# A change to a kernel

A Trainium2 kernel in Tile. Each change is traced through the code before it is run; then its result is given, and at the end why.

## The inputs

From the reference program:

~~~python
D_MODEL = 1024
BATCH = 1
SEQ = 256
DEPTH = 2
N_A = DEPTH // 2
N_B = DEPTH - N_A
N_DENSE = (DEPTH + 1) // 2
N_MOE = DEPTH // 2
CONV_WIDTH = 3
HEAD_DIM = 64
N_HEADS = D_MODEL // (2 * HEAD_DIM)
V_DIM = 2 * HEAD_DIM
D_FF = 256 * ((8 * D_MODEL // 3 + 255) // 256)
N_EXPERTS = 8
TOP_K = 2
D_FF_EXPERT = 7 * D_MODEL // 2
Q_BLOCK = 128
EPS = 1e-6
kernel_name = "yoco_shortconv_diffattn_moe"
_drawn_inputs = setup_inputs
def setup_inputs(seed: int = 0) -> dict:
    key = jax.random.key(seed)
    ks = jax.random.split(key, 24)
    D = D_MODEL
    f32 = jnp.float32
    def nrm(k, shape, scale):
        return jax.random.normal(k, shape, f32) * scale
    def gain(k, shape):
        return 1.0 + 0.02 * jax.random.normal(k, shape, f32)
    kv_width = 2 * N_HEADS * HEAD_DIM + N_HEADS * V_DIM
    return {
        "x": jax.random.normal(ks[0], (BATCH, SEQ, D), f32),
        "ln_mix": gain(ks[1], (DEPTH, D)),
        "ln_ffn": gain(ks[2], (DEPTH, D)),
        "conv_w_in": nrm(ks[3], (N_A, D, 3 * D), D ** -0.5),
        "conv_w": nrm(ks[4], (N_A, CONV_WIDTH, D), CONV_WIDTH ** -0.5),
        "conv_w_out": nrm(ks[5], (N_A, D, D), D ** -0.5),
        "ln_kv": gain(ks[6], (D,)),
        "w_kv": nrm(ks[7], (D, kv_width), D ** -0.5),
        "k_norm": gain(ks[8], (HEAD_DIM,)),
        "attn_w_q": nrm(ks[9], (N_B, D, 2 * N_HEADS * HEAD_DIM), D ** -0.5),
        "q_norm": gain(ks[10], (N_B, HEAD_DIM)),
        "lam_params": nrm(ks[11], (N_B, 4, HEAD_DIM), 0.1),
        "sub_norm": gain(ks[12], (N_B, V_DIM)),
        "attn_w_o": nrm(ks[13], (N_B, N_HEADS * V_DIM, D), (N_HEADS * V_DIM) ** -0.5),
        "ffn_w_gu": nrm(ks[14], (N_DENSE, D, 2 * D_FF), D ** -0.5),
        "ffn_w_down": nrm(ks[15], (N_DENSE, D_FF, D), D_FF ** -0.5),
        "router_w": nrm(ks[16], (N_MOE, D, N_EXPERTS), D ** -0.5),
        "moe_w_gu": nrm(ks[17], (N_MOE, N_EXPERTS, D, 2 * D_FF_EXPERT), D ** -0.5),
        "moe_w_down": nrm(ks[18], (N_MOE, N_EXPERTS, D_FF_EXPERT, D), D_FF_EXPERT ** -0.5),
    }
def setup_inputs(seed=0):
    import zlib
    import numpy as np
    out = dict(_drawn_inputs(seed))
    spreads = {}
    factors = {'ln_kv': 2.851, 'k_norm': 4.676, 'q_norm': 2.86, 'sub_norm': 3.72}
    for name, (base, spread) in spreads.items():
        noise = np.random.default_rng([zlib.crc32(name.encode()), seed]).standard_normal(out[name].shape)
        drawn = base * np.exp(spread * noise) if base else spread * noise
        out[name] = __import__('jax').numpy.asarray(drawn.astype(out[name].dtype))
    for name, factor in factors.items():
        out[name] = (out[name] * factor).astype(out[name].dtype)
    return out
~~~

## The kernel

This version passes the check below. Parts that the changes do not touch are left out, as marked.

~~~python
import math
from contextlib import ExitStack
from functools import partial
import concourse.bass as bass
import concourse.tile as tile
from concourse import mybir
from concourse._compat import with_exitstack
from concourse.masks import make_identity
F32 = mybir.dt.float32
F32R = mybir.dt.float32r
I32 = mybir.dt.int32
AF = mybir.ActivationFunctionType
ALU = mybir.AluOpType
AX = mybir.AxisListType
PSUM = bass.MemoryType.PSUM
P = 128
EPS = 1e-6
# ... lines 18 to 24 stand in the diff
TURNS = [0, 5, 1, 2, 3, 4, 6, 7]
LIGHT = 5
CONV = [6, 7, 10, 13]
ATTENTION = [
    0, 4, 7, 15, 9, 19.01, 21.01, 27.01, 26, 26.01, 27, 32.01, 32, 34, 39, 41, 42, 44, 49, 46, 46.01, 54, 55, 75.03,
    68, 40, 53.02, 52, 70, 56, 63.01, 56.01, 64, 66.02, 72.01, 71, 75.02, 75.04, 75.05, 75.06, 76, 81.02, 86, 90.01,
    89, 98, 72, 81.01, 92.01, 100, 76.01, 83, 82.01, 93, 92, 98.01, 96.01, 103, 103.01, 105.01, 105, 118, 10, 10.01,
# ... lines 32 to 40 left out
def trunk(ctx: ExitStack, tc: tile.TileContext, x, ln_mix, ln_ffn, conv_w_in, conv_w, conv_w_out,
# ... lines 42 to 44 left out
    D = x.shape[2]
    KD = D // P
    NT = x.shape[1] // P
    NE = moe_w_gu.shape[1]
    FE = moe_w_down.shape[2]
    F = ffn_w_down.shape[1]
    PE, ACT, DVE = mybir.EngineType.PE, mybir.EngineType.Activation, mybir.EngineType.DVE
    LAM_INIT = 0.8 - 0.6 * math.exp(-0.3)
    assert NT == 2 and KD == 8
    const = ctx.enter_context(tc.tile_pool(name="const", bufs=1))
    small = ctx.enter_context(tc.tile_pool(name="small", bufs=4))
# ... lines 56 to 58 left out
    hTp = ctx.enter_context(tc.tile_pool(name="hT", bufs=3))
    pairs = ctx.enter_context(tc.tile_pool(name="pairs", bufs=PAIRS))
    rooms = ctx.enter_context(tc.tile_pool(name="rooms", bufs=ROOMS))
    n_ = [0]
    def nm(s):
        n_[0] += 1
        return f"{s}_{n_[0]}"
    def room(*dims, dt=F32, pool=rooms):
        t = pool.tile([P, 2048], F32, tag="raw", name=nm("room"))
        t = t.bitcast(dt) if dt is not F32 else t
        names = "abc"[:len(dims)]
        spec = f"p ({' '.join(names)}) -> p {' '.join(names)}"
        return t[:, :math.prod(dims)].rearrange(spec, **dict(zip(names, dims)))
# ... lines 72 to 79 left out
    def load(src, pieces=1, pool=None):
        if not isinstance(src, tuple):
            m = src.shape[1] // 2
            src = (src[:, :m], src[:, m:])
        got = []
        for part in src:
# ... lines 86 to 98 left out
    def quarter(v, g, place):
        n, b = len(v), v[0].shape[1]
        hi, lo = place()
        got = [tuple(i[:, j * b:(j + 1) * b] for i in (hi, lo)) for j in range(n)]
# ... lines 103 to 125 left out
    def halves(v, g=None, fine=False, pool=()):
        got = []
# ... lines 128 to 150 left out
    def rows(acc, aT, w, first, last, outer="all", f0=0, at=(), cuts=CUTS):
# ... lines 152 to 166 left out
    xs = [const.tile([P, D], F32, tag=f"x{t}", name=f"x{t}") for t in range(NT)]
# ... lines 168 to 182 left out
    for i, src in ((0, k_norm), (1, q_norm[0])):
# ... lines 184 to 188 left out
    ident = const.tile([P, P], F32, tag="ident", name="ident")
# ... lines 190 to 192 left out
    def turned(rows_, name):
        n = rows_.shape[0]
        got = const.tile([P, n], F32, tag=name, name=name)
# ... lines 196 to 200 left out
    for _ in range(WARM):
# ... lines 202 to 209 left out
        nc.vector.tensor_reduce(ls, lpm, axis=AX.X, op=ALU.add)
# ... lines 211 to 215 left out
    def rstd_of(ss, n, scale, pre=None):
        r = small.tile([P, 16], F32, tag="rstd", name=nm("rstd"), bufs=6)[:, :n]
# ... lines 218 to 220 left out
        nc.gpsimd.tensor_scalar(r, ss, scale, EPS, op0=ALU.mult, op1=ALU.add)
# ... lines 222 to 229 left out
        nc.scalar.activation(hi, ps, AF.Copy, scale=g)
# ... lines 231 to 235 left out
    def new_T():
        return tuple(hTp.tile([P, KD, P], F32R, tag="hT" + i, name=nm("hT" + i)) for i in "hl")
    def untransposed(t):
        return t.rearrange("p k n -> p (k n)")
# ... lines 240 to 244 left out
    class Norm:
        def __init__(self):
            self.hT, self.r = {}, {}
        def half(self, t, b, acc=None):
# ... lines 249 to 252 left out
            pt = bank3()
# ... lines 254 to 259 left out
        def turn(self, t, b, acc=None):
            def run():
                with tc.high_priority():
                    self.half(t, b, acc)
            return run
# ... lines 265 to 275 left out
    nc.sync.dma_start(lp, bass.AP(tensor=lam_params.tensor, offset=lam_params.offset, ap=[[0, P], [64, 4], [1, 64]]))
# ... lines 277 to 280 left out
    def in_tile(c0, at=(), v=None):
# ... lines 282 to 284 left out
    def to_T(src, dst):
        pt = bank3()
# ... lines 287 to 305 left out
    def scaled(ps, i):
        got = [bc_[:, i, t] for t in range(NT)]
# ... lines 308 to 310 left out
    at = [(CONV[0], N.turn(1, 0)), (CONV[1], N.turn(1, 1)), (CONV[2], N.rms(0)), (CONV[3], N.rms(1))]
# ... lines 312 to 325 left out
        at = [(3, conv(h, 0, u)), (6, conv(h, 1, u))]
# ... lines 327 to 333 left out
    def glu_T(a, n, ah, al):
        m = n // P
        pt = bank3()
        for k in range(m):
            nc.tensor.transpose(pt[:, k], a[:, k * P:(k + 1) * P], ident)
        ah, al = (i.rearrange("p (k n) -> p k n", n=P) for i in (ah, al))
# ... lines 340 to 344 left out
    groups = [(f, min(512, F - f)) for f in range(0, F, 512)]
    groups.insert(1, groups.pop())
    pend = None
    for gi, (f, n) in enumerate(groups):
# ... lines 349 to 357 left out
        for t in range(NT):
            a = act_[:, 2 * (gi % 2) + t]
            nc.scalar.activation(a[:, :n], pg[t][:, :n], AF.Silu, scale=N.r[t])
            act.append(a)
        pu = [bank() for _ in range(NT)]
        cols(pu, N.of, halves(load(col_src(ffn_w_gu[0], F + f, n)), g_ffn0))
        for t in range(NT):
            nc.vector.scalar_tensor_tensor(act[t][:, :n], pu[t][:, :n], N.r[t], act[t][:, :n],
                                           op0=ALU.mult, op1=ALU.mult)
        aT = []
        def turn_act(n=n, act=act, aT=aT, gi=gi):
            for t in range(NT):
                aT.append(glu_T(act[t], n, aT_[gi % 2][:, t, 0], aT_[gi % 2][:, t, 1]))
        if pend:
            rows(acc, pend[0], halves(load(row_src(ffn_w_down[0], pend[1], pend[2]))), gi == 1, False,
# ... lines 373 to 377 left out
    rows(acc, pend[0], halves(load(row_src(ffn_w_down[0], pend[1], pend[2]))), False, True, "hh",
         at=[(10, N2.turn(0, 0, acc)), (12, N2.turn(0, 1, acc))])
    N = N2
    places[:] = [[in_split] * 4]
    local = ctx.enter_context(tc.tile_pool(name="local", bufs=2, reuse_waits="tile"))
    misc = room(2, 1024)
    heads = [room(2, 4, NT * P, dt=F32R) for _ in range(3)]
    weights = [None, room(4, 2, NT * P)]
    probs = [None, room(2, 8, P, dt=F32R)]
    values = [room(4, 512, dt=F32R, pool=pairs) for _ in range(2)]
# ... lines 388 to 394 stand in the diff
    class Normed:
        def __init__(self, ps, groups, width, pre):
            self.ps, self.groups, self.width = ps, groups, width
            sq_[0] += 1
            sq = misc[:, 0, sq_[0] % 2 * 512:sq_[0] % 2 * 512 + 512]
            nc.scalar.activation(sq, ps, AF.Square)
            ss = small.tile([P, 8], F32, tag="gss", name=nm("gss"))[:, :groups]
            nc.vector.tensor_reduce(ss, sq.rearrange("p (g w) -> p g w", w=width), axis=AX.X, op=ALU.add)
            self.r = rstd_of(ss, groups, 1.0 / width, pre)
        def scale(self):
            g, w = self.groups, self.width
            self.kn = local.tile([P, 512], F32, tag="act", name=nm("kn"))
            nc.vector.tensor_tensor(self.kn.rearrange("p (g w) -> p g w", w=w),
                                    self.ps.rearrange("p (g w) -> p g w", w=w),
                                    self.r[:, :, None].to_broadcast([P, g, w]), op=ALU.mult)
        def turn(self, g, hi, lo):
            pt = bank3()
            for k in range(4):
                nc.tensor.transpose(pt[:, k], self.kn[:, k * P:(k + 1) * P], ident)
            evac_by(hi, lo, pt, g)
    class Heads:
        def __init__(self, ps, g, room):
            self.ps, self.g, self.n = ps, g, {}
            self.h, self.l = room[:, 0], room[:, 1]
        def norm(self, t):
            def run():
                self.n[t] = Normed(self.ps[t], 8, 64, N.r[t].to_broadcast([P, 8]))
            return run
        def scale(self, t):
            return lambda: self.n[t].scale()
        def turn(self, t):
            s = slice(t * P, (t + 1) * P)
            return lambda: self.n[t].turn(self.g, self.h[:, :, s], self.l[:, :, s])
    def value(ps, t, room):
        return lambda: evac_by(room[:, 2 * t], room[:, 2 * t + 1], ps[t], N.r[t])
    class Softmax:
        def __init__(self, q, k, t):
            self.q, self.k, self.t, self.nk = q, k, t, (t + 1) * P
            self.mx = small.tile([P, 8], F32, tag="mx", name=nm("mx"))
            self.sm = {}
        def scores(self, h0, n):
            q, k, nk = self.q, self.k, self.nk
            qs = slice(self.t * P, (self.t + 1) * P)
            def run():
# ... lines 439 to 444 left out
                for h in range(h0, h0 + n):
                    for c in range(2):
                        s = weights[self.t][:, h, c]
                        nc.vector.tensor_tensor_reduce(
                            out=s, in0=ps[c][:, (h - h0) * nk:(h - h0 + 1) * nk], in1=mask[:, 2 * P - nk:],
                            scale=1.0, scalar=-3.0e38, op0=ALU.add, op1=ALU.max,
# ... lines 451 to 474 left out
        def turn(self):
            n = self.t + 1
            self.ph, self.pl = probs[self.t][:, 0], probs[self.t][:, 1]
            for b in range(n):
                pt = bank3()
                for j in range(4):
                    h, kb = divmod(4 * b + j, n)
                    nc.tensor.transpose(pt[:, j], self.sm[h, 0][:, kb * P:(kb + 1) * P], ident)
                evac(self.ph[:, 4 * b:4 * b + 4], self.pl[:, 4 * b:4 * b + 4], pt)
    mixed = {}
    def mix(sm, v, i):
        def run():
            n = sm.t + 1
            po = bank()
# ... lines 489 to 501 left out
    src = [(w_kv, 0, g_kv), (wq, 0, g_mix1), (w_kv, 512, g_kv), (wq, 512, g_mix1), (w_kv, D, g_kv),
# ... lines 503 to 509 left out
    oT = [new_T() for _ in range(NT)]
    def part(i, j, f):
        return lambda: w_[i][j][f]()
    events = (
        N.turn(1, 0, acc), N.turn(1, 1, acc), N.rms(0), N.rms(1),
        k0.norm(0), k0.norm(1), k0.scale(0), k0.turn(0), k0.scale(1), k0.turn(1),
        q0.norm(0), q0.norm(1), q0.scale(0), q0.turn(0), q0.scale(1), q0.turn(1),
        s00.scores(0, 4), s00.join, s00.combine, s01.scores(0, 2), s01.scores(2, 2), s01.join, s01.combine,
        s00.turn, s01.turn,
        k1.norm(0), k1.norm(1), k1.scale(0), k1.turn(0), k1.scale(1), k1.turn(1),
        q1.norm(0), q1.norm(1), q1.scale(0), q1.turn(0), q1.scale(1), q1.turn(1),
        s10.scores(0, 4), s10.join, s10.combine, s11.scores(0, 2), s11.scores(2, 2), s11.join, s11.combine,
        s10.turn, s11.turn,
# ... lines 523 to 525 left out
        *(part(i, j, f) for i in range(1, 8) for j in range(4) for f in (1, 2)))
# ... lines 527 to 530 left out
                if 16 * i <= p < 16 * i + 16]
    def of_(i):
        return [p for q in w_[i] for p in q[0]]
    chunks = [(f, min(1024, FE - f)) for f in range(0, FE, 1024)]
    ring, ahead = [0], []
    def new_room():
        i = ORDER[ring[0] % len(ORDER)]
# ... lines 538 to 543 stand in the diff
        src = w.rearrange("(k p) (two n) -> k p two n", p=P, two=2)[:, :, :, f:f + n]
        if n == 1024:
            return [[src[k][:, i] for i in range(2)] for k in range(KD)], [src[k] for k in range(KD)]
        return [[src[k + i] for i in range(2)] for k in range(0, KD, 2)], [None] * (KD // 2)
    def down_rooms(w, f, n):
        src = w[f:f + n].rearrange("(r i p) n -> r p i n", p=P, i=2)
        return [[src[r][:, i] for i in range(2)] for r in range(n // 256)], [src[r] for r in range(n // 256)]
    def load_room(parts, both):
        halves_, whole = new_room()
        if both is not None and whole is not None:
            nc.sync.dma_start(whole, both)
        else:
            for h, src in zip(halves_, parts):
                nc.sync.dma_start(h.rearrange("p (a b) -> p a b", a=src.shape[1]) if len(src.shape) == 3 else h, src)
        return halves_
# ... lines 559 to 572 stand in the diff
    numbers = {}
    def weights_of(e):
        if e == 0:
            return moe_w_gu[0, 0], moe_w_down[0, 0]
        return tuple(w[0, bass.ds(numbers[e], 1)].rearrange("o d n -> (o d) n") for w in (moe_w_gu, moe_w_down))
    def all_rooms():
        late_ = []
        for e in range(NE):
            for g, d in expert_rooms(*weights_of(e), e == NE - 1):
# ... lines 582 to 584 left out
        yield from late_
    srcs = all_rooms()
    def fetch(n):
        for _ in range(n):
            ahead.append(load_room(*next(srcs)))
    def next_room():
# ... lines 591 to 599 stand in the diff
    nc.gpsimd.affine_select(tri, ones, pattern=[[1, P]], compare_op=ALU.is_ge, fill=0.0, base=-1,
                            channel_multiplier=-1)
    lower = local.tile([P, NE, NE], F32, tag="lower", name="lower", bufs=1)
    nc.gpsimd.memset(lower, 1.0)
    nc.gpsimd.affine_select(lower, lower, pattern=[[1, NE], [-1, NE]], compare_op=ALU.is_ge, fill=0.0,
                            base=-1, channel_multiplier=0)
    hh = [untransposed(i) for i in new_T()]
    hl = room(NT, D, dt=F32R)
    hl = [hl[:, t] for t in range(NT)]
    hf = [untransposed(i).bitcast(F32) for i in new_T()]
    posm = local.tile([P, NT, NE], F32, tag="posm", name="posm", bufs=1)
    gate = local.tile([P, NT, NE], F32, tag="gate", name="gate", bufs=1)
    class Route:
        def __init__(self, t):
            self.t, self.xg = t, {}
            self.hf = hf[t].rearrange("p (k n) -> p k n", n=P)
# ... lines 616 to 621 stand in the diff
            nc.vector.tensor_mul(self.xg[b], xs[self.t][:, s], g_row[b])
        def high(self, b):
            s = slice(b * 512, b * 512 + 512)
            nc.scalar.activation(hh[self.t][:, s], self.xg[b], AF.Copy)
        def low(self, b):
            s = slice(b * 512, b * 512 + 512)
            nc.vector.tensor_sub(hl[self.t][:, s], self.xg[b], hh[self.t][:, s].bitcast(F32))
        def turn(self, b):
            self.pt = bank3()
            for k in range(4):
                nc.tensor.transpose(self.pt[:, k], xs[self.t][:, (4 * b + k) * P:(4 * b + k + 1) * P], ident)
        def turned(self, b):
            nc.scalar.activation(self.hf[:, 4 * b:4 * b + 4], self.pt, AF.Copy)
        def rms(self):
            for b in range(2):
                nc.scalar.activation(hf[0][:, :512], xs[self.t][:, b * 512:b * 512 + 512], AF.Square,
# ... lines 638 to 643 stand in the diff
            for k in range(4 * b, 4 * b + 4):
                nc.tensor.matmul(self.pl[:, :NE], self.hf[:, k], wr[:, k], start=k == 0, stop=k == KD - 1)
        def choose(self):
            self.lg = pl = small.tile([P, NE], F32, tag="lg", name=nm("lg"))
            nc.vector.tensor_copy(pl, self.pl[:, :NE])
            other = pl[:, None, :].to_broadcast([P, NE, NE])
            own = pl[:, :, None].to_broadcast([P, NE, NE])
            gt = small.tile([P, NE, NE], F32, tag="gt", name=nm("gt"), bufs=2)
            nc.vector.tensor_tensor(gt, other, own, op=ALU.is_gt)
            eq = small.tile([P, NE, NE], F32, tag="eq", name=nm("eq"), bufs=2)
            nc.vector.tensor_tensor(eq, other, own, op=ALU.is_equal)
# ... lines 655 to 657 left out
            nc.vector.tensor_reduce(rank, gt, axis=AX.X, op=ALU.add)
            self.sel = local.tile([P, NE], F32, tag=f"sel{self.t}", name=nm("sel"), bufs=1)
            nc.vector.tensor_scalar(self.sel, rank, 2.0, None, op0=ALU.is_lt)
        def place(self):
            pp = bank()
            for t in range(self.t + 1):
                nc.tensor.matmul(pp[:, :NE], tri if t == self.t else ones, way[t].sel, start=t == 0, stop=t == self.t)
            self.pp = pp
        def placed(self):
            pp = self.pp
            nc.vector.scalar_tensor_tensor(posm[:, self.t], pp[:, :NE], 1.0, self.sel, op0=ALU.add, op1=ALU.mult)
        def gates(self):
            nc.vector.tensor_scalar(self.lg, self.lg, self.rstd, None, op0=ALU.mult)
            mx = small.tile([P, 1], F32, tag="lmx", name=nm("lmx"))
            nc.vector.tensor_reduce(mx, self.lg, axis=AX.X, op=ALU.max, negate=True)
            self.e = small.tile([P, NE], F32, tag="e", name=nm("e"))
            nc.scalar.activation(self.e, self.lg, AF.Exp, bias=mx)
        def gated(self):
# ... lines 676 to 678 left out
            nc.vector.tensor_reduce(es, e, axis=AX.X, op=ALU.add)
            nc.vector.reciprocal(es, es)
            nc.vector.tensor_scalar(gate[:, self.t], e, es, None, op0=ALU.mult)
    way = [Route(t) for t in range(NT)]
    class Gather:
        def __init__(self, pos, banks=None, at_once=4):
            self.pos, self.banks, self.n = pos, banks, at_once
            self.oh, self.ps = [], {}
            self.xe = xe_[0]
# ... lines 688 to 694 stand in the diff
            if t == 0:
                ps = self.banks[b // n % 2] if self.banks else bank("A")
                self.ps[b] = ps[:, :n * SLOTS].rearrange("p (j s) -> p j s", s=SLOTS)
            for j in range(n):
                for i, part in enumerate((hh[t], hl[t])):
                    nc.tensor.matmul(self.ps[b][:, j], part[:, (b + j) * P:(b + j + 1) * P], self.oh[t][:, :SLOTS],
                                     start=t + i + j == 0, stop=t == NT - 1 and i == 1 and j == n - 1)
        def out(self, b):
            if b // self.n % 2:
# ... lines 704 to 738 stand in the diff
    xe_ = [keep[:, i * KD * SLOTS:(i + 1) * KD * SLOTS].rearrange("p (k s) -> p k s", s=SLOTS) for i in range(2)]
    every = keep[:, 2 * KD * SLOTS:2 * KD * SLOTS + GROUPS * P].rearrange("p (g n) -> p g n", n=P)
    twice = keep[:, 15 * P:]
    acc2 = accs()
    with tc.manual_schedule(engines={PE, ACT, DVE}):
        W0, W1 = way
        g0 = Gather(pos_of(0), at_once=AT_ONCE)
# ... lines 746 to 751 left out
        g_row = [local.tile([P, 512], F32, tag="a" + i, name=nm("g_row"), bufs=1) for i in "hl"]
        for b in range(2):
            nc.sync.dma_start(g_row[b], bass.AP(tensor=ln_ffn.tensor, offset=ln_ffn[1].offset + b * 512,
                                                ap=[[0, P], [1, 512]]))
        fetch(12)
        rows(acc2, oT, of_(6), True, False, "hk", 0, at(6))
        def warm(n):
            pw = bank()
            for _ in range(3 if n == 0 else 0):
                nc.tensor.transpose(pw[:, :P], ident, ident)
            for _ in range(n):
                nc.tensor.matmul(pw, hh[0][:, :P], hh[0][:, :512], start=True, stop=True)
        events += sorted(zip(ROUTE, (
            *(partial(f, b) for w in way for f in (w.residual, w.gain, w.high, w.low, w.turn, w.turned, w.products)
              for b in range(2)),
            *(f for w in way for f in (w.rms, w.choose, w.place, w.placed, w.gates, w.gated)),
            *(partial(g0.one_hot, t) for t in range(NT)),
            *(partial(g0.products, b, t) for t in range(NT) for b in range(0, KD, AT_ONCE)),
            *(partial(g0.out, b) for b in range(0, KD, AT_ONCE)),
            *(partial(warm, n) for n in N_WARM))),
            key=lambda e: e[0])
        rows(acc2, oT, of_(7), False, True, "kh", 4, at(7))
        run_at(at(8), 0)
    gu_ = [bank("A") for _ in range(GROUPS)]
    misc_ = [bank("A"), bank("B")]
    acc_ = [bank("B") for _ in range(GROUPS)]
    for g in range(GROUPS):
        nc.gpsimd.tensor_copy(every[:, g].rearrange("p (j s) -> p j s", s=GROUP),
                              ident[:, None, g * GROUP:(g + 1) * GROUP].to_broadcast([P, P // GROUP, GROUP]))
    a_ = [local.tile([P, 512], F32, tag="a" + i, name=nm("a" + i), bufs=1) for i in "hl"]
    aT_e = local.tile([P, 4, GROUPS, 64], F32, tag="aTe", name="aTe", bufs=1)
    H = P // 2
    y_ = untransposed(hTp.tile([P, KD, P], F32R, tag="hTh", name=nm("y"))).bitcast(F32)
    nc.gpsimd.memset(y_[SLOTS:], 0.0)
    nc.gpsimd.memset(a_[1][H:], 0.0)
    def a_of(g):
# ... lines 788 to 797 stand in the diff
            for _ in range(8 * n // 1024):
                r = rooms_of()
                run_at(at, i)
                i += 1
                for k in ([i - 1] if n == 1024 else [2 * i - 2, 2 * i - 1]):
                    for g in self.groups:
                        x = self.xe[:, k, g * GROUP:(g + 1) * GROUP]
                        for j in range(4):
                            if n == 1024:
                                w = r[j // 2][:, j % 2 * h:j % 2 * h + h]
                            else:
                                w = r[k % 2][:, j * h:j * h + h]
                            nc.tensor.matmul(gu_[g][32 * j:32 * j + 32, :h], x, w, start=k == 0, stop=k == KD - 1)
        def act(self, n):
# ... lines 812 to 819 stand in the diff
            w = P * ((len(self.groups) + 1) // 2)
            for b in range(0, m, 2):
                ps = misc_[b // 2].rearrange("p (c s) -> p c s", c=2)
                for c in range(2):
                    for i in range(w // P):
                        nc.tensor.transpose(ps[:, c, i * P:(i + 1) * P], a_[i][:, (b + c) * P:(b + c + 1) * P], ident)
            for b in range(0, m, 2):
                ps = misc_[b // 2].rearrange("p (c s) -> p c s", c=2)
                w = H * len(self.groups)
                dst = aT_e[:, b:b + 2].rearrange("p c g s -> p c (g s)")[:, :, :w]
                if b:
# ... lines 831 to 845 stand in the diff
                r = rooms_of()
                for g in self.groups:
                    for j in range(4):
                        b, c = divmod(2 * i + j % 2, m)
                        nc.tensor.matmul(acc_[g][32 * j:32 * j + 32], aT_e[:, c, g, b * GROUP:(b + 1) * GROUP],
                                         r[j % 2][:, j // 2 * 512:j // 2 * 512 + 512],
                                         start=first and i == 0, stop=last and i == m - 1)
        def take(self, h):
            c = slice(h * 512, h * 512 + 512)
            if h == 0:
                self.y = [untransposed(i) for i in new_T()]
            yh, yl = self.y
            if len(self.groups) < GROUPS:
                for g in self.groups:
                    s, ps = slice(H * g, H * g + H), acc_[g][H * h:H * h + H]
                    evac(yh[s, c], yl[s, c], ps)
                return
            for g in self.groups:
                to = y_[g * GROUP:(g + 1) * GROUP, c]
                nc.scalar.activation(to, acc_[g][64 * h:64 * h + 32], AF.Copy)
                nc.vector.tensor_add(to, acc_[g][64 * h + 32:64 * h + 64], to)
            evac(yh[:, c], yl[:, c], y_[:, c])
        def add(self, h, t):
# ... lines 869 to 876 stand in the diff
            queue.dma_start(out[0, t * P:(t + 1) * P, c:c + n], xs[t][:, c:c + n])
    def groups_of(e):
        return GROUPS if e < 0 or TURNS[e] < LIGHT else GROUPS - 1
    def experts(todo, slots, rooms_of, gates, late=None):
        seq = [(e, i) for e in todo for i in range(len(chunks))]
        pend, later, ex = None, [], {}
        for e, i in seq:
# ... lines 884 to 890 stand in the diff
            if pend:
                pe, pi = pend
                ex[pe].down(chunks[pi][1], rooms_of, pi == 0, pi == len(chunks) - 1)
                if pi == len(chunks) - 1:
                    x = ex.pop(pe)
                    x.take(0)
                    x.take(1)
                    later += [partial(x.add, h, t) for h in range(2) for t in range(NT)]
            elif late:
# ... lines 900 to 916 stand in the diff
    room_for = small.tile([P, NE], F32, tag="roomfor", name="room_for", bufs=1)
    by_turn = [small.tile([P, 2, NE], F32, tag=f"byturn{t}", name=f"by_turn{t}", bufs=1) for t in range(NT)]
    def late():
        pc = misc_[0]
        for t in range(NT):
            nc.tensor.matmul(pc[:, :NE], ones, way[t].sel, start=t == 0, stop=t == NT - 1)
# ... lines 923 to 927 left out
        other = key[:, None, :].to_broadcast([P, NE, NE])
        own = key[:, :, None].to_broadcast([P, NE, NE])
        gt = small.tile([P, NE, NE], F32, tag="gt", name=nm("gt"), bufs=2)
        nc.vector.tensor_tensor(gt, other, own, op=ALU.is_gt)
        eq = small.tile([P, NE, NE], F32, tag="eq", name=nm("eq"), bufs=2)
        nc.vector.tensor_tensor(eq, other, own, op=ALU.is_equal)
# ... lines 934 to 936 left out
        nc.vector.tensor_reduce(rank, gt, axis=AX.X, op=ALU.add)
        light = small.tile([P, NE], F32, tag="light", name="light", bufs=1)
        nc.vector.tensor_scalar(light, rank, LIGHT - 0.5, float(GROUP), op0=ALU.is_gt, op1=ALU.mult)
        nc.vector.tensor_scalar(room_for, light, -1.0, float(SLOTS), op0=ALU.mult, op1=ALU.add)
        nc.vector.tensor_add(cnt, cnt, light)
        most = small.tile([P, 1], F32, tag="most", name="most", bufs=1)
        nc.vector.tensor_reduce(most, cnt, axis=AX.X, op=ALU.max)
# ... lines 944 to 947 left out
        def in_turn(to, of):
            p = small.tile([P, NE, NE], F32, tag="gt", name=nm("gt"), bufs=2)
            nc.vector.tensor_tensor(p, whose, of[:, None, :].to_broadcast([P, NE, NE]), op=ALU.mult)
            nc.vector.tensor_reduce(to, p, axis=AX.X, op=ALU.add)
        number = small.tile([P, NE], F32, tag="number", name="number", bufs=1)
        in_turn(number, iota[:, :NE])
        nc.vector.tensor_scalar(number, number, -1.0, None, op0=ALU.add)
        nc.vector.tensor_copy(number_i, number)
        for t in range(NT):
            in_turn(by_turn[t][:, 0], posm[:, t])
            in_turn(by_turn[t][:, 1], gate[:, t])
        for e in range(1, NE):
            numbers[e] = nc.values_load(number_i[:1, e:e + 1], engines=(mybir.EngineType.SP,), min_val=0, max_val=NE - 1)
    with tc.manual_schedule(engines={PE, ACT, DVE}):
        slots[0] = g0
        experts(range(NE), slots, next_room, lambda e: [by_turn[t][:, 1, e:e + 1] for t in range(NT)], late)
    n_most = nc.values_load(most_i[:1, :1], min_val=0, max_val=NT * P)
    with tc.If(n_most > SLOTS):
        for more in range(0, NT * P - (GROUPS - 1) * GROUP, SLOTS):
            ctr = small.tile([P, 1], F32, tag="ctr", name=nm("ctr"), bufs=1)
            nc.vector.memset(ctr, 1.0)
            with tc.For_i(0, NE, 1) as i:
                me = small.tile([P, NE], F32, tag="me", name=nm("me"), bufs=1)
                nc.vector.tensor_scalar(me, iota[:, :NE], ctr, None, op0=ALU.is_equal)
                nc.vector.tensor_scalar(ctr, ctr, 1.0, None, op0=ALU.add)
                after = small.tile([P, NT, NE], F32, tag="after", name=nm("after"), bufs=1)
                nc.vector.scalar_tensor_tensor(after, posm, -float(more), room_for[:, None, :].to_broadcast([P, NT, NE]),
                                               op0=ALU.add, op1=ALU.subtract)
                pg_ = small.tile([P, 2, NT, NE], F32, tag="pg", name=nm("pg_"), bufs=1)
                for j, src in enumerate((after, gate)):
                    nc.vector.tensor_tensor(pg_[:, j], src, me[:, None, :].to_broadcast([P, NT, NE]), op=ALU.mult)
                one = small.tile([P, 2, NT], F32, tag="one", name=nm("one"), bufs=1)
                nc.vector.tensor_reduce(one, pg_, axis=AX.X, op=ALU.add)
# ... lines 981 to 991 stand in the diff
_OUTS = [((1, 256, 1024), 'float32')]
def kernel(**inputs):
    import numpy as _np
    import concourse.bacc as _bacc
    import concourse.tile as _tile
    from concourse import mybir as _mybir
# ... lines 998 to 1000 left out
    for name in _INS:
        a = _np.ascontiguousarray(inputs[name])
        arrays[f"in_{name}_dram"] = a
        args.append(nc.dram_tensor(f"in_{name}_dram", a.shape, _mybir.dt.from_np(a.dtype), kind="ExternalInput").ap())
    for i, (shape, dtype) in enumerate(_OUTS):
        dt = _mybir.dt.from_np(_np.dtype(dtype))
        args.append(nc.dram_tensor(f"out_{i}_dram", shape, dt, kind="ExternalOutput").ap())
# ... lines 1008 to 1010 left out
    got = tuple(r.results[0][f"out_{i}_dram"] for i in range(len(_OUTS)))
    return got[0]
~~~

## The check

Each version is built for the chip and then run in the instruction-level simulator with its race detector on. The run must end, and the outputs must be finite and agree with the reference within bounds. A version can fail by a data race, a semaphore race, a deadlock, NaN or inf, wrong values, a read of memory that it has not written, or a refusal by the build. The simulator fills memory that was never written with NaN and refuses most reads of bytes that still belong to an earlier tile. Tile gives a tile its slot at its first write; tiles of one tag take their slots in the order in which the code first writes them, while other ready work may be reordered; a deadlock over slots is found when the kernel is built.

## Change 1, to the kernel above

~~~diff
--- before.py
+++ after.py
@@ -18,7 +18,7 @@
 NEG = -1e30
 CUTS = [(0, 512), (512, 512)]
 SPLIT, RAW, ROOMS, PAIRS = 4, 5, 7, 5
-ORDER = "BBYYYXXXBBXXBYYSSSS"
+ORDER = "BBYYYXXXBBXXBYYSSSSXH"
 WARM, N_WARM = 14, (0, 2, 2, 4)
 GROUP, GROUPS, AT_ONCE = 32, 3, 2
 SLOTS = GROUP * GROUPS
@@ -388,7 +388,7 @@
     weights[0] = misc[:, 1].rearrange("p (h c n) -> p h c n", h=4, c=2)
     probs[0] = room(2, 4, P, dt=F32R)
     sq_ = [0]
-    mask = local.tile([P, 2 * P], F32, tag="mask", name="mask", bufs=1)
+    mask = local.tile([P, 512], F32, tag="ah", name="mask", bufs=1)[:, :2 * P]
     nc.gpsimd.memset(mask, 0.0)
     nc.gpsimd.affine_select(mask[:, P:], mask[:, P:], pattern=[[-1, P]], compare_op=ALU.is_ge,
                             fill=NEG, base=0, channel_multiplier=1)
@@ -538,6 +538,8 @@
         ring[0] += 1
         if i == "S":
             return [split.tile([P, 1024], F32R, tag=j, name=nm(j)).bitcast(F32) for j in ("hi", "lo")], None
+        if i == "H":
+            return [untransposed(t).bitcast(F32) for t in new_T()], None
         whole = room(2, 1024, pool={"X": rooms, "Y": pairs, "B": rawp}[i])
         return [whole[:, j] for j in range(2)], whole
     def gate_up_rooms(w, f, n):
@@ -559,14 +561,12 @@
     def expert_rooms(gu, down, last):
         todo = [(list(zip(*gate_up_rooms(gu, f, n))), list(zip(*down_rooms(down, f, n)))) for f, n in chunks]
         if last:
-            f, n = chunks[-1]
-            src = down[f:f + n].rearrange("(i j p) n -> i p j n", p=P, j=2)
-            todo[-1] = todo[-1][0], [([src[i][:, :, h * 512:h * 512 + 512] for i in range(2)], None) for h in range(2)]
+            todo[-1] = todo[-1][0], [(parts, None) for parts, _ in todo[-1][1]]
         return todo
     def in_order(experts_):
         got, late_ = [], []
         for gu, down in experts_:
-            for g, d in expert_rooms(gu, down, True):
+            for g, d in expert_rooms(gu, down, False):
                 got += g + late_
                 late_ = d
         return got + late_
@@ -591,9 +591,15 @@
         if not ahead:
             fetch(1)
         return ahead.pop(0)
-    iota = local.tile([P, P], F32, tag="iota", name="iota", bufs=1)
-    nc.gpsimd.iota(iota, pattern=[[1, P]], base=1, channel_multiplier=0,
+    iota = local.tile([P, NT * P], F32, tag="iota", name="iota", bufs=1)
+    nc.gpsimd.iota(iota, pattern=[[1, NT * P]], base=1, channel_multiplier=0,
                    allow_small_or_imprecise_dtypes=True)
+    info = [small.tile([P, 2], F32, tag=f"info{t}", name=f"info{t}", bufs=1) for t in range(NT)]
+    for t in range(NT):
+        nc.gpsimd.iota(info[t][:, :1], pattern=[[1, 1]], base=t * P + 1, channel_multiplier=1,
+                       allow_small_or_imprecise_dtypes=True)
+    dram = ctx.enter_context(tc.tile_pool(name="dram", bufs=1, space=bass.MemoryType.DRAM))
+    before = dram.tile([NT * P, D], F32, name="before")
     ones = local.tile([P, P], F32, tag="ones", name="ones", bufs=1)
     nc.gpsimd.memset(ones, 1.0)
     tri = local.tile([P, P], F32, tag="tri", name="tri", bufs=1)
@@ -616,6 +622,8 @@
             self.ss = small.tile([P, 2], F32, tag="ss2", name=nm("ss"))
         def residual(self, b):
             residual(acc2, self.t, b)
+            if b:
+                nc.sync.dma_start(before[self.t * P:self.t * P + P], xs[self.t])
         def gain(self, b):
             s = slice(b * 512, b * 512 + 512)
             self.xg[b] = local.tile([P, 512], F32, tag="act", name=nm("xg"))
@@ -638,6 +646,7 @@
                                      accum_out=self.ss[:, b:b + 1])
             nc.gpsimd.tensor_tensor(self.ss[:, 0:1], self.ss[:, 0:1], self.ss[:, 1:2], op=ALU.add)
             self.rstd = rstd_of(self.ss[:, 0:1], 1, 1.0 / D)
+            nc.gpsimd.tensor_copy(info[self.t][:, 1:], self.rstd)
         def products(self, b):
             if b == 0:
                 self.pl = bank()
@@ -688,7 +697,7 @@
             xe_.append(xe_.pop(0))
         def one_hot(self, t):
             o = local.tile([P, P], F32R, tag="oh", name=nm("oh"))
-            nc.vector.tensor_scalar(o, iota, self.pos[t], None, op0=ALU.is_equal)
+            nc.vector.tensor_scalar(o, iota[:, :P], self.pos[t], None, op0=ALU.is_equal)
             self.oh.append(o)
         def products(self, b, t):
             n = self.n
@@ -704,35 +713,73 @@
                 nc.vector.tensor_copy(self.xe[:, b:b + self.n], self.ps[b])
             else:
                 nc.scalar.activation(self.xe[:, b:b + self.n], self.ps[b], AF.Copy)
-        def back(self, pb, groups):
-            back = local.tile([P, NT * P], F32R, tag="back", name=nm("back"))
+        def back(self, pb):
+            self.way = local.tile([P, NT * P], F32R, tag="back", name=nm("back"))
             oh = [o.bitcast(F32) for o in self.oh]
             for t in range(NT):
-                o = oh[t]
-                if len(groups) < GROUPS:
-                    o = twice
-                    nc.vector.tensor_copy(o.rearrange("p (g i s) -> p g i s", g=2, i=2),
-                                          oh[t][:, :H].rearrange("p (g s) -> p g s", g=2)[:, :, None, :]
-                                          .to_broadcast([P, 2, 2, GROUP]))
-                nc.tensor.transpose(pb[:, t * P:(t + 1) * P], o, ident)
-            nc.scalar.activation(back, pb[:, :NT * P], AF.Copy)
+                nc.tensor.transpose(pb[:, t * P:(t + 1) * P], oh[t], ident)
             n = NT * P
             for t in range(NT):
                 nc.tensor.matmul(pb[:, n:n + 1], oh[t], way[t].rstd, start=t == 0, stop=t == NT - 1)
-            own = small.tile([P, 1], F32, tag="own", name=nm("own"))
-            nc.vector.tensor_copy(own, pb[:, n:n + 1])
-            n += 1
+            self.own = small.tile([P, 1], F32, tag="own", name=nm("own"))
+            nc.vector.tensor_copy(self.own, pb[:, n:n + 1])
+            nc.scalar.activation(self.way, pb[:, :NT * P], AF.Copy)
+        def factors(self, pb):
             for g in range(GROUPS):
-                nc.tensor.matmul(pb[:, n + g:n + g + 1], every[:, g], own, start=True, stop=True)
-            r = small.tile([P, GROUPS], F32, tag="re", name=nm("re"))
-            nc.vector.tensor_copy(r, pb[:, n:n + GROUPS])
-            return back, r
-        def steps(self):
-            def some(b):
+                nc.tensor.matmul(pb[:, g:g + 1], every[:, g], self.own, start=True, stop=True)
+            self.r = small.tile([P, GROUPS], F32, tag="re", name=nm("re"))
+            nc.vector.tensor_copy(self.r, pb[:, :GROUPS])
+    class Fetch:
+        r = None
+        def __init__(self, pos, groups):
+            self.pos, self.groups = pos, groups
+            self.xe = xe_[0]
+            xe_.append(xe_.pop(0))
+        def one_hot(self):
+            self.oh = []
+            for t in range(NT):
+                o = local.tile([P, P], F32, tag="oh", name=nm("oh"))
+                nc.vector.tensor_scalar(o, iota[:, :P], self.pos[t], None, op0=ALU.is_equal)
+                self.oh.append(o)
+        def numbers(self):
+            pb = misc_[0]
+            n = 2
+            for t in range(NT):
+                nc.tensor.matmul(pb[:, :n], self.oh[t], info[t], start=t == 0, stop=t == NT - 1)
+            if self.groups < GROUPS:
                 for t in range(NT):
-                    self.products(b, t)
-                self.out(b)
-            return [lambda: [self.one_hot(t) for t in range(NT)], *(partial(some, b) for b in range(0, KD, self.n))]
+                    nc.vector.tensor_copy(twice.rearrange("p (g i s) -> p g i s", g=2, i=2),
+                                          self.oh[t][:, :H].rearrange("p (g s) -> p g s", g=2)[:, :, None, :]
+                                          .to_broadcast([P, 2, 2, GROUP]))
+                    nc.tensor.matmul(pb[:, 2:3], twice, info[t][:, :1], start=t == 0, stop=t == NT - 1)
+                n = 3
+            got = small.tile([P, 4], F32, tag="got", name=nm("got"))
+            nc.vector.tensor_copy(got[:, :n], pb[:, :n])
+            self.got, self.mine = got, got[:, 2:3] if n == 3 else got[:, :1]
+            number = small.tile([P, 1], I32, tag="tokens", name=nm("tokens"))
+            nc.vector.tensor_scalar(number, got[:, :1], -1.0, 0.0, op0=ALU.add, op1=ALU.max)
+            m = self.groups * GROUP
+            nc.gpsimd.indirect_dma_start(out=rows_[:m], out_offset=None, in_=before[:, :],
+                                         in_offset=bass.IndirectOffsetOnAxis(ap=number[:m, :1], axis=0))
+        def scale(self):
+            self.way = local.tile([P, NT * P], F32R, tag="back", name=nm("back"))
+            nc.vector.tensor_scalar(self.way, iota, self.mine, None, op0=ALU.is_equal)
+            m = self.groups * GROUP
+            nc.scalar.activation(rows_[:m], rows_[:m], AF.Copy, scale=self.got[:m, 1:2])
+        def turn(self, b):
+            pt = misc_[b].rearrange("p (k n) -> p k n", n=P)
+            for k in range(4):
+                nc.tensor.transpose(pt[:, k], rows_[:, (4 * b + k) * P:(4 * b + k + 1) * P], ident)
+            for k in range(4):
+                dst, g = self.xe[:, 4 * b + k], g_ffn1[:, 4 * b + k:4 * b + k + 1]
+                if k % 2:
+                    nc.vector.tensor_scalar(dst, pt[:, k, :SLOTS], g, None, op0=ALU.mult)
+                else:
+                    nc.scalar.activation(dst, pt[:, k, :SLOTS], AF.Copy, scale=g)
+        def first_steps(self):
+            return [self.one_hot, self.numbers]
+        def last_steps(self):
+            return [lambda: (self.scale(), self.turn(0)), lambda: self.turn(1)]
     def pos_of(e):
         return [posm[:, t, e:e + 1] for t in range(NT)]
     keep = room(2, 1024).rearrange("p a b -> p (a b)")
@@ -788,10 +835,7 @@
         return a_[g // 2][H * (g % 2):H * (g % 2) + H]
     class Expert:
         def __init__(self, gather, gates, groups):
-            self.xe, self.gates, self.groups = gather.xe, gates, range(groups)
-            self.gather = gather
-        def way_back(self, pb):
-            self.back, self.r = self.gather.back(pb, self.groups)
+            self.gather, self.xe, self.gates, self.groups = gather, gather.xe, gates, range(groups)
         def gate_up(self, n, rooms_of, at=()):
             h = n // 2
             i = 0
@@ -812,8 +856,13 @@
             h = n // 2
             for g in self.groups:
                 s = local.tile([P, 512], F32, tag="act", name=nm("act"))
-                nc.scalar.activation(s[H:, :h], gu_[g][:H, :h], AF.Silu, scale=self.r[:H, g:g + 1])
-                nc.vector.scalar_tensor_tensor(a_of(g)[:, :h], gu_[g][H:, :h], self.r[H:, g:g + 1], s[H:, :h],
+                r = self.gather.r
+                if r is None:
+                    nc.scalar.activation(s[H:, :h], gu_[g][:H, :h], AF.Silu)
+                    nc.vector.tensor_mul(a_of(g)[:, :h], gu_[g][H:, :h], s[H:, :h])
+                    continue
+                nc.scalar.activation(s[H:, :h], gu_[g][:H, :h], AF.Silu, scale=r[:H, g:g + 1])
+                nc.vector.scalar_tensor_tensor(a_of(g)[:, :h], gu_[g][H:, :h], r[H:, g:g + 1], s[H:, :h],
                                                op0=ALU.mult, op1=ALU.mult)
         def turn(self, n):
             m = n // 256
@@ -831,15 +880,30 @@
                     nc.vector.tensor_copy(dst, ps[:, :, :w])
                 else:
                     nc.scalar.activation(dst, ps[:, :, :w], AF.Copy)
-        def down_half(self, h, n, rooms_of):
-            m = n // 128
-            r = rooms_of()
-            for i in range(m):
-                for g in self.groups:
-                    j = 2 * h + (i + g) % 2
-                    b, c = divmod(i, m // 2)
-                    nc.tensor.matmul(acc_[g][32 * j:32 * j + 32], aT_e[:, c, g, b * GROUP:(b + 1) * GROUP],
-                                     r[i // 2][:, i % 2 * 512:i % 2 * 512 + 512], start=False, stop=i >= m - 2)
+        def down_last(self, n, rooms_of):
+            m = n // 256
+            for i in range(2 * m):
+                if i % 2 == 0:
+                    r = rooms_of()
+                b, c = divmod(i, m)
+                for h in range(2):
+                    for g in self.groups:
+                        j = 2 * h + (i + g) % 2
+                        nc.tensor.matmul(acc_[g][32 * j:32 * j + 32], aT_e[:, c, g, b * GROUP:(b + 1) * GROUP],
+                                         r[i % 2][:, h * 512:h * 512 + 512], start=False, stop=i >= 2 * m - 2)
+        def take_last(self):
+            y = untransposed(new_T()[0]).bitcast(F32)
+            for h in range(2):
+                c = slice(h * 512, h * 512 + 512)
+                nc.scalar.activation(y[:H, c], acc_[0][H * h:H * h + H], AF.Copy)
+                nc.vector.tensor_copy(y[H:, c], acc_[1][H * h:H * h + H])
+            for h in range(2):
+                c = slice(h * 512, h * 512 + 512)
+                for t in range(NT):
+                    po = (misc_ + gu_)[2 * h + t]
+                    nc.tensor.matmul(po, self.gather.way.bitcast(F32)[:, t * P:(t + 1) * P], y[:, c], start=True, stop=True)
+                    nc.vector.scalar_tensor_tensor(xs[t][:, c], po, self.gates[t], xs[t][:, c], op0=ALU.mult, op1=ALU.add)
+                store(h * 512, 512)
         def down(self, n, rooms_of, first, last):
             m = n // 256
             for i in range(m):
@@ -869,8 +933,10 @@
             po = misc_[t]
             s = slice(h * 512, h * 512 + 512)
             for i, part in enumerate(self.y):
-                nc.tensor.matmul(po, self.back[:, t * P:(t + 1) * P], part[:, s], start=i == 0, stop=i == 1)
+                nc.tensor.matmul(po, self.gather.way[:, t * P:(t + 1) * P], part[:, s], start=i == 0, stop=i == 1)
             nc.vector.scalar_tensor_tensor(xs[t][:, s], po, self.gates[t], xs[t][:, s], op0=ALU.mult, op1=ALU.add)
+    rows_ = untransposed(hTp.tile([P, KD, P], F32R, tag="hTl", name=nm("rows"))).bitcast(F32)
+    nc.gpsimd.memset(rows_[SLOTS:], 0.0)
     def store(c=0, n=D):
         for t in range(NT):
             queue = nc.scalar if t and c + n == D else nc.sync
@@ -884,7 +950,13 @@
             n = chunks[i][1]
             if i == 0:
                 ex[e] = Expert(slots.pop(e), gates(e), groups_of(e))
-                later.append(lambda x=ex[e]: x.way_back(misc_[0]))
+                if e == 0:
+                    later += [lambda: None, lambda: g0.back(misc_[1]), lambda: None, lambda: g0.factors(misc_[0])]
+            if i == (1 if e == 0 else 0) and 0 <= e < NE - 1:
+                slots[e + 1] = Fetch([by_turn[t][:, 0, e + 1:e + 2] for t in range(NT)], groups_of(e + 1))
+                later += slots[e + 1].first_steps()
+            if i == 2 and 0 <= e < NE - 1:
+                later += slots[e + 1].last_steps()
             at = [(2 + j, later.pop(0)) for j in range(min(5, len(later)))] if n == 1024 else []
             ex[e].gate_up(n, rooms_of, at)
             ex[e].act(n)
@@ -900,17 +972,16 @@
                 late()
             ex[e].turn(n)
             pend = e, i
-            if i == 1 and e >= 0 and e < NE - 1:
-                slots[e + 1] = Gather([by_turn[t][:, 0, e + 1:e + 2] for t in range(NT)], misc_)
-                later += slots[e + 1].steps()
         x, n = ex.pop(pend[0]), chunks[-1][1]
+        if late:
+            x.down_last(n, rooms_of)
+            x.take_last()
+            return
+        x.down(n, rooms_of, False, True)
         for h in range(2):
-            x.down_half(h, n, rooms_of)
             x.take(h)
-        for h in range(2):
             for t in range(NT):
                 x.add(h, t)
-            store(h * 512, 512)
     slots = {}
     most_i = small.tile([P, 1], I32, tag="mosti", name="most_i", bufs=1)
     number_i = small.tile([P, NE], I32, tag="numberi", name="number_i", bufs=1)
@@ -981,11 +1052,12 @@
                 gu, down = (w[0, bass.ds(i, 1)].rearrange("o d n -> (o d) n") for w in (moe_w_gu, moe_w_down))
                 todo = in_order([(gu, down)])
                 slots = {}
-                slots[-1] = Gather([one[:, 0, t:t + 1] for t in range(NT)], misc_)
-                for step in slots[-1].steps():
+                slots[-1] = Fetch([one[:, 0, t:t + 1] for t in range(NT)], GROUPS)
+                for step in slots[-1].first_steps() + slots[-1].last_steps():
                     step()
                 experts([-1], slots, lambda: load_room(*todo.pop(0)),
                         lambda e: [one[:, 1, t:t + 1] for t in range(NT)])
+        store()
 _INS = ['x', 'ln_mix', 'ln_ffn', 'conv_w_in', 'conv_w', 'conv_w_out', 'ln_kv', 'w_kv', 'k_norm', 'attn_w_q',
         'q_norm', 'lam_params', 'sub_norm', 'attn_w_o', 'ffn_w_gu', 'ffn_w_down', 'router_w', 'moe_w_gu',
         'moe_w_down']
~~~

### Trace

1. The diff, in order:
- `ORDER` grows from 19 to 21 letters, adding one X and one H.
- `mask` becomes a `[P, 512]` tile under tag `ah`, sliced to 256 columns.
- `new_room` gains "H", a pair of `hTp` tiles (tags `hTh`, `hTl`).
- `expert_rooms` and `in_order` change the layout of the last down rooms.
- `iota` widens to 256 columns; `info[t]` (`[P, 2]`) and the DRAM tile `before` are new.
- `Route.residual` stores `xs[t]` to `before`; `Route.rms` copies `rstd` into `info`.
- `Gather.back` splits into `back` and `factors`; `steps` goes.
- `Fetch` is new: one-hot, a matmul for token numbers, an indirect gather into `rows_`, scaling, transposes into `xe`.
- `act` handles `r is None`; `down_last` and `take_last` replace `down_half`.
- `rows_` is a new `hTl` tile with `nc.gpsimd.memset(rows_[SLOTS:], 0.0)`.
- `experts` reschedules these steps; the overflow loop uses `Fetch`, then `store()`.

2. Can the new `mask` block tag `ah`, whose `bufs=1`? The later holders are `g_row[0]` and then `a_[0]`. `mask` is last read by `scores`, whose events stand ahead of the routing part where `g_row` is loaded. The `g_row` DMA waits for that release, and no mask reader waits for `g_row`. Size: mask had 1024 bytes of its own and iota grows by 512, so space does not rise here.

3. Can room "H" deadlock over `hTh`/`hTl`, three slots each? `next_room` fetches only when `ahead` is empty, and H sits at ring index 20, beyond `fetch(12)`. At its first write the other possible `hTh` holders are `y_` and one `self.y`; for `hTl` they are `rows_` and one `self.y`. That makes three of each. `hh` and `hf` have their last readers in routing and `g0`. The next `take` comes after the H matmuls in code order. No cycle appears.

4. `before` and `info`: `residual(b)` with `b == 1` stores the whole of `xs[t]`. `ROUTE` is left out, so the order of b=0 and b=1 cannot be read from the page; the event list names b=0 first. The write to the DRAM tile and the gather from it pass through one tracked tile. `info[t][:, :1]` comes from iota as `t*128 + 1 + p`, and column 1 from `rstd`, both before `numbers`. Both columns are written.

5. `g0`: at e=0, `later` holds four entries, placed at rooms 2 to 5 of the first `gate_up`. `back` fills `own`, then `factors` fills `r`, both before `act(1024)`. In `back` the way uses columns 0 to 255 of `misc_[1]` and the own column is 256, inside one 512-column bank. The group starting at column 256 clears written bits but not data, as the Trainium skill's PSUM page states, so the finished transposes survive. Closed.

6. `Fetch.numbers`: `pb[:, :2]` receives the sum over tokens of one-hot times (number, rstd). An empty slot yields 0, so `number` is max(-1, 0) = 0 and its row is multiplied by 0. `twice` is `keep[:, 1920:2048]`, past `every`, which ends at 1536 + 384 = 1920. The group on column 2 starts only after columns 0 and 1 are complete. `way` compares iota 1..256 with the number; 0 matches nothing. For a light expert the duplicated rows `64g + 32i + s` match the layout of `take`. The arithmetic closes.

7. Who writes `rows_` before its first read? The tile has 128 partitions. The memset writes `rows_[SLOTS:]`, with SLOTS = 32*3 = 96, so partitions 96 to 127. The gather writes `rows_[:m]`, with `m = self.groups * GROUP`. The first Fetch is made at e=0, i=1 with `groups_of(e + 1)`, so `groups_of(1)`. That returns `GROUPS if e < 0 or TURNS[e] < LIGHT else GROUPS - 1`. `TURNS = [0, 5, 1, ...]`, so `TURNS[1]` is 5, `LIGHT` is 5, and 5 < 5 is false. The result is 2, and m = 64.

8. For that first Fetch, partitions 0 to 63 are gathered and 96 to 127 zeroed. Does anything write 64 to 95? `scale` does `nc.scalar.activation(rows_[:m], rows_[:m], ...)`, again 0 to 63. No other printed line writes `rows_`. Then `turn(0)` and `turn(1)` run `nc.tensor.transpose(pt[:, k], rows_[:, (4 * b + k) * P:...], ident)`, which takes all 128 partitions as input. Partitions 64 to 95 are read while the tile has never written them.

9. Might a wider gather come first? e=0 uses `g0`, which does not touch `rows_`. `TURNS[2]` is 1, so the Fetch for e=2 has m = 96, but it is made at e=1, after the e=1 Fetch has turned. The overflow loop with GROUPS comes after all experts. So the first turn always meets 32 unwritten partitions, whatever the routing, since `groups_of` is decided at build time.

10. What do those bytes hold? Tag `hTl` has three slots and has already served `oT`, `hh[1]` and `hf[1]`. The slot taken by `rows_` therefore carries an earlier tile's bytes in partitions 64 to 95, and the check refuses such a read. That only columns `:SLOTS` of the result are copied, and that a light expert uses 64 of them, does not help: the transpose reads the rows at its input, and columns 64 to 95 are copied into `xe` as well.

11. Remaining places: `act` without `r` multiplies a PSUM operand by an SBUF one, one PSUM input. `take_last` fills y[:64] and y[64:], all 128 partitions, and the last expert has `TURNS[7]` = 7, so two groups. Its four outputs use `misc_[0]`, `misc_[1]`, `gu_[0]`, `gu_[1]`, four banks. `down_last` takes rooms with both 512-column halves present, matching the new layout. The int32 offsets for the gather are written on all 128 partitions. No fault here.

12. Weighing: the ROUTE order is unseen and carries no verdict. Step 3's slots close. The read of `rows_[64:96]` at the first `turn` is certain on every schedule and comes before any output. The forecast is a refused read of bytes that the tile has not written and that an earlier `hTl` tile left.

Verdict before the run: it reads memory that it has not written, or goes out of bounds (chance of passing: 4 in 100).

### Result

The version passed the check. It also gave the right result on a Trainium2 chip.

## Why change 1 passed

A near version deadlocked:

~~~text
DeadlockException: Deadlock detected!
Tile back_662_4734 (needed by I-4735, InstTensorScalarPtr from kernel.py::766) is waiting for a slot of tag 'back' of pool 'local' (bufs=2); all of that tag's slots are held by back_590_3882, back_608_4146.
If the tiles on a line above must be live at the same time, raise bufs= for their tag or give some of them another tag.
  line 1081, in kernel: with _tile.TileContext(nc, schedule_with_timeline_sim=True) as tc:
~~~

From that version to this one:

~~~diff
--- before.py
+++ after.py
@@ -387,8 +387,7 @@
     values = [room(4, 512, dt=F32R, pool=pairs) for _ in range(2)]
     weights[0] = misc[:, 1].rearrange("p (h c n) -> p h c n", h=4, c=2)
-    shared = room(2, 1024)
-    probs[0] = shared.bitcast(F32R)[:, 0].rearrange("p (i h n) -> p i h n", i=2, h=4)
+    probs[0] = room(2, 4, P, dt=F32R)
     sq_ = [0]
-    mask = shared[:, 1, :2 * P]
+    mask = local.tile([P, 512], F32, tag="ah", name="mask", bufs=1)[:, :2 * P]
     nc.gpsimd.memset(mask, 0.0)
     nc.gpsimd.affine_select(mask[:, P:], mask[:, P:], pattern=[[-1, P]], compare_op=ALU.is_ge,
@@ -757,5 +756,5 @@
             got = small.tile([P, 4], F32, tag="got", name=nm("got"))
             nc.vector.tensor_copy(got[:, :n], pb[:, :n])
-            self.got = got
+            self.got, self.mine = got, got[:, 2:3] if n == 3 else got[:, :1]
             number = small.tile([P, 1], I32, tag="tokens", name=nm("tokens"))
             nc.vector.tensor_scalar(number, got[:, :1], -1.0, 0.0, op0=ALU.add, op1=ALU.max)
@@ -763,7 +762,7 @@
             nc.gpsimd.indirect_dma_start(out=rows_[:m], out_offset=None, in_=before[:, :],
                                          in_offset=bass.IndirectOffsetOnAxis(ap=number[:m, :1], axis=0))
+        def scale(self):
             self.way = local.tile([P, NT * P], F32R, tag="back", name=nm("back"))
-            nc.vector.tensor_scalar(self.way, iota, got[:, n - 1 if n == 3 else 0:][:, :1], None, op0=ALU.is_equal)
-        def scale(self):
+            nc.vector.tensor_scalar(self.way, iota, self.mine, None, op0=ALU.is_equal)
             m = self.groups * GROUP
             nc.scalar.activation(rows_[:m], rows_[:m], AF.Copy, scale=self.got[:m, 1:2])
~~~

The tightest place is tag `back`, with two slots. `g0.back` takes the first. It is read by `add` for expert 0, queued in `later` only after that expert's last `down`, in the trip e=1, i=0. That trip's `gate_up` comes first and runs `first_steps()` of the Fetch for expert 2. In the near version `numbers` wrote `self.way`: the Fetch for expert 1 held the second slot, and the one for expert 2 asked for a third ahead of the reads that free the first. The message shows this: `back_662_4734` waits on `back_590_3882` and `back_608_4146`; matching them to g0 and Fetches 1 and 2 is likely, since no expert is named.

Here `numbers` keeps `self.got` and `self.mine` and writes no `back` tile, and `scale` writes `self.way` in `last_steps()`, queued at i == 2. The four adds run at e=1, i=1, so a slot is free. Two ways suffice. The deciding rule, from the message, is that a third live `back` tile cannot get a slot.

Rows 64 to 95 of `rows_` also do no harm when m is 64: the transpose puts them in columns 64 to 95 of `xe`, and `range(2)` reads only columns 0 to 63. The old bytes must be finite; the passing runs agree with that.

The trace in hindsight. Steps 7 to 9 count correctly: `rows_[:m]` with m = 64 and `rows_[SLOTS:]` from 96 leave 64 to 95 unwritten by this tile. Step 10 then took for certain that the check refuses the read. The pass refutes that, though no message states why. Step 10 also dismissed the unused columns, which are what keeps the values right: `xe` columns 64 to 95 are copied but a two-group expert's matmuls never read them. Step 12's ranking fell with it.

No step counted tag `back`. Step 6 looked only at the values of `way`. Listing `local.tile([P, NT * P], F32R, tag="back", ...)` in `Gather.back` and `Fetch.scale` against the `later` queue would have shown the real risk and that i == 2 closes it.

To carry over. When a change moves the first write of a two-slot tile into a prefetch queue, play the queue by hand until the oldest holder's last read. For leftover rows in a transpose, ask whether they are finite and whether their output columns are read.
